# A change to a kernel

A Trainium2 kernel in Tile. Each change is traced through the code before it is run; then its result is given, and at the end why.

## The inputs

From the reference program:

~~~python
D_MODEL = 1024
BATCH = 1
SEQ = 1024
DEPTH = 1
D_CONV = D_MODEL
CONV_A_WIDTH = 3
GDN_HEADS = D_MODEL // 128
HEAD_K = 128
HEAD_V = 128
KEY_DIM = GDN_HEADS * HEAD_K
VAL_DIM = GDN_HEADS * HEAD_V
CONV_QKV_WIDTH = 5
N_DIR = 2
CHUNK = 64
NORM_EPS = 1e-6
L2_EPS = 1e-6
SPLITS = (D_CONV, D_CONV, D_CONV, D_CONV,
          KEY_DIM, KEY_DIM, VAL_DIM, VAL_DIM,
          N_DIR * GDN_HEADS, N_DIR * GDN_HEADS,
          D_MODEL, D_MODEL)
N_IN = sum(SPLITS)
kernel_name = "hybrid_conv_gdn_bidir_adaln"
_drawn_inputs = setup_inputs
def setup_inputs(seed: int = 0) -> dict:
    key = jax.random.key(seed)
    ks = jax.random.split(key, 16)
    f32 = jnp.float32
    x = jax.random.normal(ks[0], (BATCH, SEQ, D_MODEL), f32)
    c = jax.random.normal(ks[1], (BATCH, D_MODEL), f32)
    w_ada = jax.random.normal(ks[2], (DEPTH, D_MODEL, 3 * D_MODEL), f32) * D_MODEL ** -0.5
    b_ada = jax.random.normal(ks[3], (DEPTH, 3 * D_MODEL), f32) * 0.02
    norm_w = 1.0 + 0.01 * jax.random.normal(ks[4], (DEPTH, D_MODEL), f32)
    w_in = jax.random.normal(ks[5], (DEPTH, D_MODEL, N_IN), f32) * D_MODEL ** -0.5
    conv_a_w = jax.random.normal(ks[6], (DEPTH, CONV_A_WIDTH, D_CONV), f32) * CONV_A_WIDTH ** -0.5
    conv_qkv_w = jax.random.normal(ks[7], (DEPTH, CONV_QKV_WIDTH, 2 * KEY_DIM + VAL_DIM), f32) * CONV_QKV_WIDTH ** -0.5
    a_log = jnp.log(jax.random.uniform(ks[8], (DEPTH, N_DIR, GDN_HEADS), f32, 1.0, 16.0))
    dt = jnp.exp(jax.random.uniform(ks[9], (DEPTH, N_DIR, GDN_HEADS), f32,
                                    float(np.log(1e-3)), float(np.log(1e-1))))
    dt_bias = dt + jnp.log(-jnp.expm1(-dt))
    gdn_norm_w = 1.0 + 0.01 * jax.random.normal(ks[10], (DEPTH, HEAD_V), f32)
    w_pa = jax.random.normal(ks[11], (DEPTH, D_CONV, D_MODEL), f32) * D_CONV ** -0.5
    w_pb = jax.random.normal(ks[12], (DEPTH, VAL_DIM, D_MODEL), f32) * VAL_DIM ** -0.5
    w_o = jax.random.normal(ks[13], (DEPTH, D_MODEL, D_MODEL), f32) * D_MODEL ** -0.5
    final_norm_w = 1.0 + 0.01 * jax.random.normal(ks[14], (D_MODEL,), f32)
    return {"x": x, "c": c, "w_ada": w_ada, "b_ada": b_ada, "norm_w": norm_w, "w_in": w_in,
            "conv_a_w": conv_a_w, "conv_qkv_w": conv_qkv_w, "a_log": a_log, "dt_bias": dt_bias,
            "gdn_norm_w": gdn_norm_w, "w_pa": w_pa, "w_pb": w_pb, "w_o": w_o,
            "final_norm_w": final_norm_w}
def setup_inputs(seed=0):
    import zlib
    import numpy as np
    out = dict(_drawn_inputs(seed))
    spreads = {}
    factors = {'norm_w': 5.217, 'gdn_norm_w': 64.0, 'final_norm_w': 33.173, 'a_log': 8.0, 'dt_bias': 8.0}
    for name, (base, spread) in spreads.items():
        noise = np.random.default_rng([zlib.crc32(name.encode()), seed]).standard_normal(out[name].shape)
        drawn = base * np.exp(spread * noise) if base else spread * noise
        out[name] = __import__('jax').numpy.asarray(drawn.astype(out[name].dtype))
    for name, factor in factors.items():
        out[name] = (out[name] * factor).astype(out[name].dtype)
    return out
~~~

## The kernel

This version passes the check below. Parts that the changes do not touch are left out, as marked.

~~~python
from contextlib import ExitStack, contextmanager
import concourse.bass as bass
import concourse.tile as tile
from concourse import mybir
from concourse._compat import with_exitstack
from concourse.masks import make_identity
F32 = mybir.dt.float32
F32R = mybir.dt.float32r
AF = mybir.ActivationFunctionType
ALU = mybir.AluOpType
PSUM = bass.MemoryType.PSUM
DRAM = bass.MemoryType.DRAM
P = 128
T = 1024
KT = 8
H = 8
NC = 8
EPS = 1e-6
# ... lines 19 to 25 stand in the diff
        self.key, self.ready, self.left, self.after = (prio, seq), 0.0, 0, []
class Slot:
    def __init__(self):
        self.read = self.write = self.fill = 0.0
        self.reads, self.writes, self.fills = [], [], []
class Scheduler:
    HOP = 0.1
    def __init__(self, pe):
        self.pe, self.t, self.prio, self.seq = pe, 0.0, 2, 0
        self.where, self.count, self.slots = {}, {}, {}
        self.free, self.queue, self.table, self.waiting = {}, {}, None, 0
        self.done, self.held = set(), set()
    @contextmanager
    def priority(self, n):
        before, self.prio = self.prio, n
        yield
        self.prio = before
    def next_slot(self, pool, tag, bufs):
        return id(pool), tag, self.count.get((id(pool), tag), 0) % bufs
    def place(self, ap, pool, tag, bufs):
        self.where[ap.tensor.name] = self.next_slot(pool, tag, bufs)
        self.count[id(pool), tag] = self.count.get((id(pool), tag), 0) + 1
        return ap
    def parts(self, ap):
        name = ap.tensor.name
        slot = self.where.get(name, name)
# ... lines 52 to 54 left out
        return [self.slots.setdefault((slot, i), Slot()) for i in range(p, p + (ap.shape[0] + 31) // 32)]
# ... lines 56 to 58 left out
    def record(self, engine, issue, outs, ins, cost, extra, table, fill):
        op = Op(engine, issue, cost, extra, table, self.prio, self.seq)
        self.seq += 1
        op.reads = [s for ap in ins for s in self.parts(ap)]
        op.writes = [s for ap in outs for s in self.parts(ap)]
        op.fill = fill
        deps = set()
        for s in op.reads:
            op.ready = max(op.ready, s.write, s.fill)
            deps.update(s.writes, s.fills)
        for s in op.writes:
            op.ready = max(op.ready, s.read, s.fill)
            deps.update(s.reads, s.fills)
            if fill:
                op.ready = max(op.ready, s.write)
                deps.update(s.writes)
        op.left = len(deps)
        for d in deps:
            d.after.append(op)
        for s in op.reads:
            s.reads.append(op)
        for s in op.writes:
            (s.fills if fill else s.writes).append(op)
        self.waiting += 1
        if not op.left:
            self.queue.setdefault(engine, []).append(op)
    def issue(self, op, at):
        load = 1.28 if op.table and op.table != self.table else 0.0
        self.table = op.table or self.table
        op.issue()
        self.free[op.engine] = at + op.cost + load
        end = at + op.cost + load + op.extra + self.HOP
# ... lines 91 to 93 left out
        for s in op.writes:
            if op.fill:
                s.fills.remove(op)
                s.fill = max(s.fill, end)
# ... lines 98 to 100 left out
        for d in op.after:
            d.left -= 1
            d.ready = max(d.ready, end)
            if not d.left:
                self.queue.setdefault(d.engine, []).append(d)
        self.waiting -= 1
    def can(self, outs, ins):
        r = 0.0
        for ap in ins:
            for s in self.parts(ap):
                if s.writes or s.fills:
                    return None
                r = max(r, s.write, s.fill)
        for ap in outs:
            for s in self.parts(ap):
                if s.reads or s.fills:
                    return None
                r = max(r, s.read, s.fill)
        return r
    def ready(self, what, *a):
        if what == "need":
            return 0.0 if a[0] in self.done else None
        if what == "tile":
            return 0.0 if self.clear(self.next_slot(a[0], a[2], a[4])) else None
        if what == "bank":
            slot = self.next_slot(a[0], "b", 2)
            if slot in self.held or not self.clear(slot):
                return None
            r = self.can([], a[2])
            return None if r is None else max([r] + [self.slots[slot, i].read for i in range(4) if (slot, i) in self.slots])
        if what in ("matmul", "transpose"):
            return self.can([a[0]], a[1])
        return 0.0
    def step(self, stream):
        what, a, back = stream[1][0], stream[1][1:], None
        if what == "bank":
            slot = self.next_slot(a[0], "b", 2)
            self.held.add(slot)
            back = self.place(a[0].tile([P, 512], F32, tag="b", name=a[1]), a[0], "b", 2)
        elif what == "tile":
            pool, shape, tag, name, bufs, dtype = a
            back = self.place(pool.tile(shape, dtype, tag=tag, name=name, bufs=bufs), pool, tag, bufs)
# ... lines 143 to 156 stand in the diff
                for s in self.parts(ap):
                    s.read = max(s.read, self.t)
        try:
            stream[1] = stream[0].send(back)
            return True
        except StopIteration:
            return False
    def run(self, streams):
        live = [[g, next(g)] for g in streams]
        while live or self.waiting:
            again = True
            while again:
                again = False
                for s in list(live):
                    while s[1][0] in ("need", "tile", "free", "mark") and self.ready(*s[1]) is not None:
                        again = True
                        if not self.step(s):
                            live.remove(s)
                            break
            best = pick = engine = None
            for e, ops in self.queue.items():
                if ops:
                    at = max(self.free.get(e, 0.0), min(op.ready for op in ops))
                    if best is None or at < best:
                        best, engine = at, e
            first = None
            for s in live:
                r = self.ready(*s[1])
                if r is not None and (first is None or r < first):
                    first, pick = r, s
# ... lines 187 to 201 stand in the diff
                self.issue(op, best)
class Engine:
    def __init__(self, sched, name, engine):
        self._sched, self._name, self._engine = sched, name, engine
    def cost(self, op, outs, ins):
        n = outs[0].free_size() / 1000.0
        if self._name == "dma":
            return max(0.46, min(outs[0].nbytes(), ins[0].nbytes()) / 360e3), 2.2
        if self._name == "act":
            return 0.07 + 0.83 * n + 0.09 * (len(ins) > 1) + 0.09 * (len(outs) > 1), 0.0
        if self._name == "pool":
            return (0.1 + 2.2 * n if "tensor" in op else 0.04 + 0.7 * n), 0.0
        fast = op in ("tensor_copy", "tensor_scalar", "memset") and ins and ins[0].space != PSUM
        return 0.07 + 0.06 * (op == "scalar_tensor_tensor") + (0.52 if fast else 1.04) * n, 0.0
    def __getattr__(self, op):
        real = getattr(self._engine, op)
        def call(*args, **kw):
            aps = [x for x in args if isinstance(x, bass.AP)]
            outs = aps[:1] + [kw[k] for k in ("out", "accum_out") if k in kw]
            ins = aps[1:] + [v for k, v in kw.items() if k not in ("out", "accum_out") and isinstance(v, bass.AP)]
            outs = [o for o in outs if o is not None]
            table = next((x for x in args if x in (AF.Silu, AF.Exp, AF.Sigmoid)), None) if self._name == "act" else None
            cost, extra = self.cost(op, outs, ins)
            self._sched.record(self._name, lambda: real(*args, **kw), outs, ins, cost, extra, table, op == "memset")
        return call
@with_exitstack
def block(ctx: ExitStack, tc: tile.TileContext, x, cT, wada, badaT, nwT, win, wab, cva, cvq,
          alog, dtb, gnw, wpa, wpb, wo, fnw, out, dbg=None):
    nc = tc.nc
    sched = Scheduler(nc.tensor)
    V, S, G, Q = (Engine(sched, n, e) for n, e in (("dve", nc.vector), ("act", nc.scalar), ("pool", nc.gpsimd),
# ... lines 233 to 236 left out
    wp = pool("wp", 2)
    dr = pool("dr", 1, space=DRAM)
    pp = pool("pp", 2, space=PSUM)
    pg = pool("pg", 2, space=PSUM)
    pc = pool("pc", 2, space=PSUM)
    po = pool("po", 2, space=PSUM)
# ... lines 243 to 248 left out
    cvq_t = cp.tile([P, 24, 5], F32, name="cvq_t")
    cva_t = cp.tile([P, 8, 3], F32, name="cva_t")
    gnw_t = cp.tile([P, 1], F32, name="gnw_t")
    sc_t = cp.tile([P, KT], F32, name="sc_t")
    badaT_t = cp.tile([P, 24], F32, name="badaT_t")
# ... lines 254 to 259 left out
    def mm(out, lhsT, rhs, **kw):
        return "matmul", out, (lhsT, rhs), kw
    def tr(out, in_):
        return "transpose", out, (in_, ident), {}
    def get(pl, name, *deps):
        return "bank", pl, name, deps
    def free(ps):
        return "free", ps
    def tile_of(pl, shape, tag, name, bufs, dtype=F32):
        return "tile", pl, shape, tag, name, bufs, dtype
    def urgent():
        return sched.priority(0)
    def kmul(ps, w, k, half):
        wh, wl = (t[:, ch(k)] for t in w)
        sl = ch(half, 512)
# ... lines 275 to 281 stand in the diff
        for q in range(2):
            raw = yield tile_of(wp, [P, 512], "wraw", f"wr_{name}_{q}", 2)
            with sched.priority(1):
                Q.dma_start(raw, src[:, ch(q, 512)])
                S.activation(hi[:, ch(q, 512)], raw, AF.Copy)
                G.tensor_tensor(lo[:, ch(q, 512)], raw, hi[:, ch(q, 512)].bitcast(F32), ALU.subtract)
        weights[name] = hi, lo
        yield "mark", ("w", name)
    def loader(i=0, n=None):
        while n is None or i < n:
            yield "need", ("want", i)
            if wanted[i] is None:
                return
            yield from load_weights(wp, *wanted[i])
            i += 1
    def want(src, name):
        wanted.append(None if src is None else (src, name))
        return "mark", ("want", len(wanted) - 1)
    ctx.enter_context(tc.manual_schedule(engines={nc.tensor.engine}))
    hctx = ctx.enter_context(ExitStack())
    hp = hctx.enter_context(tc.tile_pool(name="hp", bufs=1))
    hhi = [hp.tile([P, T], F32R, name=f"hhi{k}") for k in range(KT)]
    hlo = [hp.tile([P, T], F32R, name=f"hlo{k}") for k in range(KT)]
    gctx = ctx.enter_context(ExitStack())
    gctx.enter_context(tc.manual_schedule(engines={e.engine for e in (nc.vector, nc.scalar, nc.gpsimd, nc.sync)}))
# ... lines 307 to 311 left out
    G.affine_select(out=maskF, in_=maskF, pattern=[[1, P]], compare_op=ALU.is_ge, fill=NEG,
                    base=0, channel_multiplier=-1)
    G.affine_select(out=maskB, in_=maskB, pattern=[[-1, P]], compare_op=ALU.is_ge, fill=NEG,
# ... lines 315 to 320 left out
    rows = gc_.tile([P, 512], F32R, name="rows")
    selc = gc_.tile([P, 64], F32R, name="selc")
    gcm = gc_.tile([P, 16, NC], F32, name="gcm")
    beta = gc_.tile([P, 16, NC], F32, name="beta")
    exps = gc_.tile([P, 3, 16, NC], F32, name="exps")
    negeg = gc_.tile([P, 16, NC], F32, name="negeg")
    eg, esuf, gl = exps[:, 0], exps[:, 1], exps[:, 2]
    with tc.tile_pool(name="st", bufs=1) as st:
        cT_t = st.tile([P, KT], F32, name="cT_t")
# ... lines 330 to 339 stand in the diff
        triB = st.tile([P, P], F32, name="triB")
        G.affine_select(out=triF, in_=ones, pattern=[[1, P]], compare_op=ALU.is_ge, fill=0.0,
                        base=0, channel_multiplier=-1)
        G.affine_select(out=triB, in_=ones, pattern=[[-1, P]], compare_op=ALU.is_ge, fill=0.0,
                        base=0, channel_multiplier=1)
        lowh = st.tile([P, P], F32, name="lowh")
        G.affine_select(out=lowh, in_=ones, pattern=[[0, P]], compare_op=ALU.is_ge, fill=0.0,
                        base=63, channel_multiplier=-1)
        triFc = st.tile([P, P], F32, name="triFc")
        triBc = st.tile([P, P], F32, name="triBc")
        sufF = st.tile([P, P], F32, name="sufF")
        sufB = st.tile([P, P], F32, name="sufB")
        V.tensor_tensor(triFc, triF, lowh, ALU.subtract)
        V.tensor_tensor(sufF, ones, triF, ALU.subtract)
        V.tensor_tensor(sufB, ones, triB, ALU.subtract)
        V.tensor_tensor(triBc, lowh, sufB, ALU.subtract)
        for half in range(2):
            b = 64 * half
            V.tensor_tensor(selc[:, 32 * half : 32 * half + 32], ident[:, b : b + 32],
# ... lines 359 to 370 stand in the diff
        mod = st.tile([P, 16], F32, name="mod")
        wabr = st.tile([P, KT, 32], F32, name="wabr")
        Q.dma_start(wabr, wab)
        wab1 = st.tile([P, KT, P], F32R, name="wab1")
        wab2 = st.tile([P, KT, P], F32R, name="wab2")
        G.memset(wab1.bitcast(F32), 0.0)
        G.memset(wab2.bitcast(F32), 0.0)
        S.activation(wab1[:, :, 0:32], wabr, AF.Copy)
        S.activation(wab2[:, :, 0:32], wabr, AF.Copy)
        V.tensor_tensor(wab1[:, :, 32:64], wabr, wab1[:, :, 0:32].bitcast(F32), ALU.subtract)
# ... lines 381 to 402 stand in the diff
                    if nb % 3 == 2:
                        S.activation(dst, srcp, AF.Copy)
                    else:
# ... lines 406 to 422 stand in the diff
                    V.scalar_tensor_tensor(acc, ws[0][:, d, :], sc_t[:, d : d + 1], acc, ALU.mult, ALU.add)
                t = ws[1]
                for d in range(KT):
# ... lines 426 to 457 stand in the diff
                for half in range(2):
                    banks.append((yield get(pl, f"{name}_{half}")))
            for k in range(KT):
                yield "need", ("h", k)
                for half in range(2):
# ... lines 463 to 472 stand in the diff
            for i in range(2):
                for half in range(2):
                    S.activation(xpads[i][:, 2 + 512 * half : 514 + 512 * half], banks[2 + 2 * i + half], AF.Copy)
# ... lines 476 to 498 stand in the diff
            V.tensor_scalar(beta, beta, 1.0, None, ALU.add)
            V.reciprocal(beta, beta)
            V.scalar_tensor_tensor(ax, xs, -1.0, xs, ALU.mult, ALU.min)
            S.activation(e_, ax, AF.Exp)
            V.tensor_scalar(z_, e_, 2.0, None, ALU.add)
            V.reciprocal(z_, z_)
            V.tensor_tensor(z_, z_, e_, ALU.mult)
            V.tensor_tensor(z2, z_, z_, ALU.mult)
            V.tensor_scalar(pl, z2, 1.0 / 15, None, ALU.mult)
            for o in (13, 11, 9, 7, 5, 3):
                V.scalar_tensor_tensor(pl, pl, 1.0 / o, z2, ALU.add, ALU.mult)
            V.scalar_tensor_tensor(pl, pl, 1.0, z_, ALU.add, ALU.mult)
            V.tensor_scalar(xs, xs, 0.0, None, ALU.max)
            V.scalar_tensor_tensor(xs, pl, 2.0, xs, ALU.mult, ALU.add)
            yield free(abp)
            V.tensor_tensor(g, xs, ea[:, :, None].to_broadcast([P, 16, NC]), ALU.mult)
            tab = yield get(pg, "tab", g)
            gf, gb = (g[:, 8 * d : 8 * d + 8, :].rearrange("p a c -> p (a c)") for d in range(2))
            for i, (mf, mb) in enumerate(((triFc, triBc), (triF, triB), (sufF, sufB), (ones, ones))):
                yield mm(tab[:, 128 * i : 128 * i + 64], mf, gf)
                yield mm(tab[:, 128 * i + 64 : 128 * i + 128], mb, gb)
            V.tensor_copy(gcm.rearrange("p a c -> p (a c)"), tab[:, 0:128])
            S.activation(exps.rearrange("p k a c -> p (k a c)"), tab[:, 128:512], AF.Exp)
            V.tensor_scalar(negeg, eg, -1.0, None, ALU.mult)
# ... lines 523 to 529 stand in the diff
                V.tensor_copy(gpads[0][:, :, o : o + 8], g[:, 0:8, :].rearrange("p a c -> p c a"))
                V.tensor_copy(gpads[1][:, :, o + 8 : o + 16], g[:, 8:16, :].rearrange("p a c -> p c a"))
                V.tensor_copy(gpads[2][:, :, o + 16 : o + 32], eg.rearrange("p a c -> p c a"))
            ps = yield get(pg, "rows_ps", *gpads)
            for half in range(2):
                for cc in range(4):
                    c = 4 * half + cc
                    slot = ps[64 * half : 64 * half + 64, P * cc : P * cc + P]
                    yield mm(slot, gpads[0][:, c, :], triFc, start=True, stop=False)
                    yield mm(slot, gpads[1][:, c, :], triBc, start=False, stop=False)
                    yield mm(slot, gpads[2][:, c, :], ident, start=False, stop=True)
            S.activation(rows, ps, AF.Copy)
# ... lines 542 to 548 stand in the diff
    def big(tag, name, bufs=1):
        return tile_of(gp, [P, T], tag, name, bufs)
    def product_of(name, half):
        ps = yield get(pp, f"pp_{name}_{half}", weights[name][0])
        for k in range(KT):
            yield from kmul(ps, weights[name], k, half)
        return ps
    def conv5(xp, ct, dst):
        V.tensor_scalar(dst, xp[:, 0:T], cvq_t[:, ct, 0:1], None, ALU.mult)
        for j in range(1, 5):
            V.scalar_tensor_tensor(dst, xp[:, j : j + T], cvq_t[:, ct, j : j + 1], dst, ALU.mult, ALU.add)
        S.activation(dst, dst, AF.Silu)
    npad = [0]
    tiles = {}
    def conv(h, name, ct0, tag, bufs, ready=None):
        xp = xpads[npad[0] % 2]
        npad[0] += 1
        for half in range(2):
            if ready is None or ready:
                ps = ready[half] if ready else (yield from product_of(f"{name}{h}", half))
                with urgent():
                    S.activation(xp[:, 2 + 512 * half : 514 + 512 * half], ps, AF.Copy)
                yield free(ps)
        dst = yield big(tag, f"{name}T{h}", bufs)
        conv5(xp, ct0 + h, dst)
        tiles[name, h] = dst
        yield "mark", (name, h)
    def sigmoid(name, j, dst_d):
        xp = xpads[npad[0] % 2]
        npad[0] += 1
        for half in range(2):
            ps = yield from product_of(f"{name}{j}", half)
            with urgent():
                S.activation(xp[:, 2 + 512 * half : 514 + 512 * half], ps, AF.Sigmoid)
            yield free(ps)
        Q.dma_start(dst_d[j], xp[:, 2 : T + 2])
    def silu_z(h):
        sz = yield big("tmp", f"sz{h}", 2)
        for half in range(2):
            ps = yield from product_of(f"z{h}", half)
            with urgent():
                S.activation(sz[:, ch(half, 512)], ps, AF.Silu)
            yield free(ps)
        tiles["z", h] = sz
        yield "mark", ("z", h)
    def sel(i, half):
        return selc[:, i + 32 * half : i + 32 * half + 1].to_broadcast([P, P])
    ghead = {}
    def prep_k(h):
        yield ("need", ("k", h))
        if h >= 2:
            yield ("need", ("chain_e", h - 2))
        kT = tiles["k", h]
        ktok = yield big("ktok", f"ktok{h}", 2)
        kss = yield tile_of(gp, [P, 5, NC], "kss", f"kss{h}", 2)
        cols = yield tile_of(gp, [P, 3, 2, NC], "cols", f"cols{h}", 2)
        junk = yield tile_of(gp, [P, P], "sqj", f"sqj{h}", 1)
        D = []
        for d in range(2):
            D.append((yield big(f"D{d}", f"D{d}_{h}", 2)))
        N = []
# ... lines 610 to 612 left out
        for half in range(2):
# ... lines 614 to 639 left out
        for half in range(2):
# ... lines 641 to 675 left out
    def prep_q(h):
# ... lines 677 to 679 left out
        kT, D, junk = gh["kT"], gh["D"], gh["junk"]
        qT = tiles["q", h]
        qss = yield tile_of(gp, [P, 3, NC], "qss", f"qss{h}", 2)
        qg = [(yield big("qg0", f"qg0_{h}", 2)), qT]
        for half in range(2):
# ... lines 685 to 691 left out
        for half in range(2):
# ... lines 693 to 712 left out
        for half in range(2):
# ... lines 714 to 721 left out
    def chain(h):
# ... lines 723 to 726 left out
        kT, ktok, A, N, N3, Vb, bk, wk = (gh[n] for n in ("kT", "ktok", "A", "N", "N3", "Vb", "bk", "wk"))
# ... lines 728 to 804 left out
        def omul(c, lt, rt):
            first = sum(seen[4 * (c // 4) : 4 * (c // 4) + 4]) == 0
# ... lines 807 to 809 left out
        for n in range(NC):
# ... lines 811 to 823 left out
            for d, c in enumerate(cs):
                yield mm(cb[d][:, 128:256], U[d][:, ch(c)], rr[d])
                if n < NC - 1:
                    with urgent():
                        vw[d] = yield tile_of(gp, [P, P], f"vw{d}", f"vw{h}_{d}_{n}", 1)
                        S.activation(vw[d], cb[d][:, 128:256], AF.Copy, scale=wk[:, d, c : c + 1])
            with urgent():
                for d, c in enumerate(cs):
                    vn[d] = yield tile_of(gp, [P, P], f"vn{d}", f"vn{h}_{d}_{n}", 1)
                    S.activation(vn[d], cb[d][:, 128:256], AF.Copy, scale=bk[:, d, c : c + 1])
            if n < NC - 1:
                for d, c in enumerate(cs):
                    yield mm(cb[d][:, 256:384], ktok[:, ch(c)], vw[d])
                    with urgent():
                        sn = yield tile_of(gp, [P, P], f"S{d}", f"S{h}_{d}_{n}", 2)
                        if n:
                            V.scalar_tensor_tensor(sn, St[d], gl[:, 8 * d + h, c : c + 1], cb[d][:, 256:384],
                                                   ALU.mult, ALU.add)
# ... lines 842 to 846 left out
        for d in range(2):
            yield free(cb[d])
        oss = yield tile_of(gp, [P, 3, NC], "oss", f"oss{h}", 2)
        os_ = vp
        for half in range(2):
            S.activation(os_[:, ch(half, 512)], ob[half], AF.Copy)
            yield free(ob[half])
        for c in range(NC):
            S.activation(junk, os_[:, ch(c)], AF.Square, accum_out=oss[:, 0, c : c + 1])
        V.scalar_tensor_tensor(oss[:, 1], oss[:, 0], 1.0 / 128, qss[:, 1], ALU.mult, ALU.mult)
        V.tensor_scalar(oss[:, 1], oss[:, 1], EPS, None, ALU.add)
# ... lines 858 to 860 left out
        for c in range(NC):
            V.tensor_scalar(os_[:, ch(c)], os_[:, ch(c)], oss[:, 2, c : c + 1], None, ALU.mult)
        yield ("mark", ("chain_e", h))
        yield ("mark", ("chain", h))
    def head_out(h):
        yield ("need", ("chain", h))
        yield ("need", ("z", h))
        sz, os_ = tiles["z", h], ghead[h]["vp"]
        for half in range(2):
            ps = yield get(po, f"otp{h}_{half}", os_)
            for cc in range(4):
                yield tr(ps[:, ch(cc)], os_[:, ch(4 * half + cc)])
            V.scalar_tensor_tensor(sz[:, ch(half, 512)], ps, gnw_t[:, 0:1], sz[:, ch(half, 512)], ALU.mult, ALU.mult)
            yield free(ps)
        Q.dma_start(yb_d[h], sz)
        yield ("mark", ("out", h))
    def fill():
        jobs = []
# ... lines 879 to 886 stand in the diff
        gates = [(G_A + j, f"ga{j}", sigmoid("ga", j, sga_d), []) for j in range(8)]
        gates += [(G_B + j, f"gb{j}", sigmoid("gb", j, sgb_d), []) for j in range(8)]
        def choose():
            if jobs and (not gates or len(gates) <= RESERVE or all(n in sched.done for n in jobs[0][3])):
                return jobs.pop(0)
# ... lines 892 to 899 stand in the diff
            for n in job[3]:
                yield "need", n
            yield "need", ("w", job[1])
# ... lines 903 to 909 stand in the diff
        return pl.tile([P, 512], F32, tag="b", name=name)
    def wtile(src, name):
        with tc.high_priority():
            hi = wp.tile([P, KT * P], F32R, tag="whi", name=f"wh_{name}")
            lo = wp.tile([P, KT * P], F32R, tag="wlo", name=f"wl_{name}")
            for q in range(2):
                raw = wp.tile([P, 512], F32, tag="wraw", name=f"wr_{name}_{q}")
                Q.dma_start(raw, src[:, ch(q, 512)])
                S.activation(hi[:, ch(q, 512)], raw, AF.Copy)
                G.tensor_tensor(lo[:, ch(q, 512)], raw, hi[:, ch(q, 512)].bitcast(F32), ALU.subtract)
        return hi, lo
    def product(w, mhi, mlo, half, name):
        ps = bank(pp, f"pp_{name}_{half}")
        for k in range(KT):
# ... lines 924 to 927 left out
            PE.matmul(ps, wl, mhi[k][:, sl], start=False, stop=k == KT - 1)
# ... lines 929 to 931 left out
    yhi = [yp.tile([P, T], F32R, name=f"yhi{k}") for k in range(KT)]
    ylo = [yp.tile([P, T], F32R, name=f"ylo{k}") for k in range(KT)]
    with tc.tile_pool(name="ap", bufs=2, reuse_waits="tile") as ap:
# ... lines 935 to 938 left out
        for j in range(8):
            xp = axp[j % 2]
            bg = ap.tile([P, T], F32, tag="bg", name=f"bg{j}", bufs=1)
            w = wtile(win[A_BG + j], f"bg{j}")
            for half in range(2):
                ps = product(w, hhi, hlo, half, f"bg{j}")
                with tc.high_priority():
                    S.activation(bg[:, ch(half, 512)], ps, AF.Copy)
            w = wtile(win[A_X + j], f"ax{j}")
            for half in range(2):
                ps = product(w, hhi, hlo, half, f"ax{j}")
                V.tensor_tensor(xp[:, 1 + 512 * half : 513 + 512 * half], ps, bg[:, ch(half, 512)], ALU.mult)
            acc = ap.tile([P, T], F32, tag="acc", name=f"acc{j}", bufs=2)
            V.tensor_scalar(acc, xp[:, 0:T], cva_t[:, j, 0:1], None, ALU.mult)
            for i in range(1, 3):
                V.scalar_tensor_tensor(acc, xp[:, i : i + T], cva_t[:, j, i : i + 1], acc, ALU.mult, ALU.add)
            w = wtile(win[A_CG + j], f"cg{j}")
            for half in range(2):
                ps = product(w, hhi, hlo, half, f"cg{j}")
                V.tensor_tensor(acc[:, ch(half, 512)], ps, acc[:, ch(half, 512)], ALU.mult)
            sz = ap.tile([P, T], F32, tag="az", name=f"az{j}", bufs=1)
            w = wtile(win[A_Z + j], f"az{j}")
            for half in range(2):
                ps = product(w, hhi, hlo, half, f"az{j}")
                with tc.high_priority():
                    S.activation(sz[:, ch(half, 512)], ps, AF.Silu)
            V.tensor_tensor(acc, acc, sz, ALU.mult)
            S.activation(yhi[j], acc, AF.Copy)
            V.tensor_tensor(ylo[j], acc, yhi[j].bitcast(F32), ALU.subtract)
# ... lines 968 to 972 left out
    with tc.tile_pool(name="bs", bufs=2, reuse_waits="tile") as bs:
# ... lines 974 to 995 left out
                raw = wp.tile([P, 512], F32, tag="wraw", name=f"wor{n}_{k}")
# ... lines 997 to 1005 left out
    with tc.tile_pool(name="ms", bufs=1, reuse_waits="tile", side="right") as ms:
# ... lines 1007 to 1020 left out
    ep = ctx.enter_context(tc.tile_pool(name="ep", bufs=1, reuse_waits="tile"))
# ... lines 1022 to 1024 left out
    psm = bank(pc, "psg")
    gcol = ep.tile([P, KT], F32, name="gcol")
    for j in range(8):
        wt = ep.tile([P, KT, P], F32, tag="wadag", name=f"wadag{j}", bufs=3)
# ... lines 1029 to 1032 left out
    for half in range(2):
        ps = bank(pg, f"gbc{half}")
# ... lines 1035 to 1061 left out
def layout(inputs):
    import numpy as np
    def f(name):
        return np.asarray(inputs[name])
# ... lines 1066 to 1071 left out
    wada = f("w_ada")[0]
# ... lines 1073 to 1090 left out
def build(nc, arrays, dbg=None, **kw):
    aps = {n: nc.dram_tensor(f"in_{n}", a.shape, mybir.dt.from_np(a.dtype), kind="ExternalInput").ap()
# ... lines 1093 to 1104 left out
~~~

## The check

Each version is built for the chip and then run in the instruction-level simulator with its race detector on. The run must end, and the outputs must be finite and agree with the reference within bounds. A version can fail by a data race, a semaphore race, a deadlock, NaN or inf, wrong values, a read of memory that it has not written, or a refusal by the build. The simulator fills memory that was never written with NaN and refuses most reads of bytes that still belong to an earlier tile. Tile gives a tile its slot at its first write; tiles of one tag take their slots in the order in which the code first writes them, while other ready work may be reordered; a deadlock over slots is found when the kernel is built. The race detector takes semaphore waits and drains, with what follows from them, as order. Queue order serves between TensorE's matmuls and transposes, except in the row-tile case below; on another engine it does not order a compute instruction's write after an earlier compute instruction's read, whatever the distance. It also counts as data races, when nothing orders them, two engines on one PSUM bank and 32-partition quadrant, reads included; two matmuls from different row tiles of one tiling mode into one bank and quadrant; and two Pool instructions in which different Q7 cores both read or both write the same 16 partitions, the cores being counted from each operand's start partition. A wait on an engine's compute instruction covers its earlier compute instructions. Most reads of SBUF or PSUM bytes last written under another tensor's name are refused, padding included.

## Change 1, to the kernel above

~~~diff
--- before.py
+++ after.py
@@ -19,7 +19,6 @@
 NEG = -1.0e4
 A_BG, A_CG, A_X, A_Z, Q0, K0, V0, Z0, G_A, G_B = (8 * i for i in range(10))
 RESERVE = 8
-PELOG = []
 class Op:
     def __init__(self, engine, issue, cost, extra, table, prio, seq):
         self.engine, self.issue, self.cost, self.extra, self.table = engine, issue, cost, extra, table
@@ -143,14 +142,13 @@
         elif what == "free":
             self.held.discard(self.where[a[0].tensor.name])
         elif what == "mark":
-            self.done.add(a[0]); print("MARK %.1f"%self.t, a[0])
+            self.done.add(a[0])
         elif what in ("matmul", "transpose"):
             out, ins, kw = a
             getattr(self.pe, what)(out, *ins, **kw)
             n = ins[1].free_size() if what == "matmul" else P
             passes = 2 if what == "transpose" else 4 if ins[1].dtype == F32 else 1
-            PELOG.append(self.t)
-            self.t += n * passes / 2400.0 + 0.003
+            self.t += max(n, ins[0].shape[0]) * passes / 2400.0 + 0.003
             for s in self.parts(out):
                 s.write = max(s.write, self.t + self.HOP)
             for ap in ins:
@@ -187,15 +185,10 @@
                     if r <= self.t:
                         break
             if pick is not None and (engine is None or max(self.t, first) < best):
-                if first > self.t + 0.5:
-                    print("JUMP %.1f -> %.1f"%(self.t, first), [(z[0].__name__, z[0].gi_frame.f_locals.get('h'), z[1][0], (z[1][1] if z[1][0]=='need' else getattr(z[1][1],'name','')), self.ready(*z[1])) for z in live if z[1][0]!='need' or z[0].__name__=='fill'])
                 self.t = max(self.t, first)
                 if not self.step(pick):
                     live.remove(pick)
             else:
-                if engine is None:
-                    print("DEAD", self.t, self.waiting)
-                    for z in live: print(z[0].__name__, z[0].gi_frame.f_locals.get('h'), [getattr(q,'name',q) for q in z[1]][:6])
                 assert engine is not None, "streams wait for each other"
                 op = min((op for op in self.queue[engine] if op.ready <= best), key=lambda op: op.key)
                 self.queue[engine].remove(op)
@@ -275,7 +268,7 @@
         yield mm(ps, wh, hhi[k][:, sl], start=k == 0, stop=False)
         yield mm(ps, wh, hlo[k][:, sl], start=False, stop=False)
         yield mm(ps, wl, hhi[k][:, sl], start=False, stop=k == KT - 1)
-    weights, wanted = {}, []
+    weights, wanted, early = {}, [], {}
     def load_weights(pl, src, name, tag="w"):
         hi = yield tile_of(pl, [P, KT * P], f"{tag}hi", f"wh_{name}", 2, F32R)
         lo = yield tile_of(pl, [P, KT * P], f"{tag}lo", f"wl_{name}", 2, F32R)
@@ -330,10 +323,9 @@
         nw_t = st.tile([P, KT], F32, name="nw_t")
         alog_t = st.tile([P, 16], F32, name="alog_t")
         dtb_t = st.tile([P, 16], F32, name="dtb_t")
-        for t, src in ((cT_t, cT), (badaT_t, badaT), (nw_t, nwT), (cvq_t, cvq), (cva_t, cva), (gnw_t, gnw)):
-            Q.dma_start(t, src)
-        Q.dma_start(alog_t, alog.to_broadcast([P, 16]))
-        Q.dma_start(dtb_t, dtb.to_broadcast([P, 16]))
+        with urgent():
+            Q.dma_start(cT_t, cT)
+            S.activation(sc_t, cT_t, AF.Silu)
         ones = st.tile([P, P], F32, name="ones")
         G.memset(ones, 1.0)
         triF = st.tile([P, P], F32, name="triF")
@@ -359,12 +351,8 @@
                             ident[:, b + 32 : b + 64], ALU.add)
         selab = st.tile([64, 32], F32, name="selab")
         V.tensor_tensor(selab, ident[0:64, 0:32], ident[0:64, 32:64], ALU.add)
-        S.activation(sc_t, cT_t, AF.Silu)
         ea = st.tile([P, 16], F32, name="ea")
-        S.activation(ea, alog_t, AF.Exp)
-        V.tensor_scalar(ea, ea, -1.0, None, ALU.mult)
         bp1 = st.tile([P, KT], F32, name="bp1")
-        V.tensor_scalar(bp1, badaT_t[:, 8:16], 1.0, None, ALU.add)
         ones_c = ones[:, 0:1]
         xnT = st.tile([P, KT, T], F32, name="xnT")
         junk = st.tile([P, T], F32, name="junk")
@@ -381,22 +369,28 @@
         def norm_x():
             xts = []
             def load(t):
-                xt = yield tile_of(st, [P, T], "xt", f"xt{t}", 4)
+                xt = yield tile_of(st, [P, T], "xt", f"xt{t}", 8)
                 xts.append(xt)
-                rs = yield tile_of(st, [P, 4], "rs", f"rs{t}", 4)
+                rs = yield tile_of(st, [P, 4], "rs", f"rs{t}", 8)
                 with urgent():
                     Q.dma_start(xt, x[0, ch(t), :])
                     S.activation(junk, xt, AF.Square, accum_out=rs[:, 0:1])
                     V.tensor_scalar(rs[:, 1:2], rs[:, 0:1], 1.0 / T, EPS, ALU.mult, ALU.add)
                     G.tensor_tensor(rs[:, 2:3], rs[:, 1:2], neg_half[:, 0:1], ALU.pow)
                     V.tensor_scalar(xt, xt, rs[:, 2:3], None, ALU.mult)
-            for t in range(4):
+            for t in range(8):
                 yield from load(t)
+            for t, src in ((badaT_t, badaT), (nw_t, nwT), (cvq_t, cvq), (cva_t, cva), (gnw_t, gnw)):
+                Q.dma_start(t, src)
+            Q.dma_start(alog_t, alog.to_broadcast([P, 16]))
+            Q.dma_start(dtb_t, dtb.to_broadcast([P, 16]))
+            V.tensor_scalar(bp1, badaT_t[:, 8:16], 1.0, None, ALU.add)
+            yield "mark", "x loads"
             nb = 0
             for t in range(8):
                 xt = xts[t]
                 for q in range(2):
-                    ps = yield get((pg, pp, pc, po)[nb % 4], f"xtp{t}_{q}", xt)
+                    ps = yield get((pp, pc, po)[nb % 3], f"xtp{t}_{q}", xt)
                     for k in range(4):
                         yield tr(ps[:, ch(k)], xt[:, ch(4 * q + k)])
                     dst, srcp = xnT[:, 4 * q : 4 * q + 4, ch(t)], ps.rearrange("p (k t) -> p k t", k=4)
@@ -406,17 +400,20 @@
                         V.tensor_copy(dst, srcp)
                     yield free(ps)
                     nb += 1
-                if t + 4 < 8:
-                    yield from load(t + 4)
+                yield "mark", ("x", t)
             yield "mark", "x"
         def modulate():
-            accs = []
+            yield "need", "x loads"
+            loaded = {}
+            psm = yield get(pg, "psm")
             def load(k):
                 ws = []
                 for j, col in ((0, 8 + k), (1, k)):
-                    wt = yield tile_of(st, [P, KT, P], "wada", f"wada{k}_{j}", 4)
+                    if k < 4:
+                        yield "need", ("x", 2 * k + j)
+                    wt = yield tile_of(st, [P, T], "xt", f"wada{k}_{j}", 8)
                     Q.dma_start(wt, wada[col])
-                    ws.append(wt)
+                    ws.append(wt.rearrange("p (d c) -> p d c", d=KT))
                 acc = yield tile_of(st, [P, P], "acc", f"acc{k}", 3)
                 V.tensor_scalar(acc, ws[0][:, 0, :], sc_t[:, 0:1], None, ALU.mult)
                 for d in range(1, KT):
@@ -426,32 +423,36 @@
                     S.activation(t[:, d, :], t[:, d, :], AF.Copy, scale=sc_t[:, d : d + 1])
                 for n in (4, 2, 1):
                     G.tensor_tensor(t[:, 0:n], t[:, 0:n], t[:, n : 2 * n], ALU.add)
-                accs.append((acc, t[:, 0]))
+                loaded[k] = acc, t[:, 0]
             for k in range(2):
                 yield from load(k)
-            yield "need", "x"
-            psm = yield get(pg, "psm")
             for k in range(KT):
                 if k + 2 < KT:
                     yield from load(k + 2)
                 for j in range(2):
-                    yield mm(psm[:, 2 * k + j : 2 * k + j + 1], accs[k][j], ones[:, 0:1])
-                V.scalar_tensor_tensor(mod[:, 2 * k : 2 * k + 1], psm[:, 2 * k : 2 * k + 1], bp1[:, k : k + 1],
-                                       nw_t[:, k : k + 1], ALU.add, ALU.mult)
-                V.tensor_tensor(mod[:, 2 * k + 1 : 2 * k + 2], psm[:, 2 * k + 1 : 2 * k + 2],
-                                badaT_t[:, k : k + 1], ALU.add)
-                xk = xnT[:, k, :]
-                V.tensor_scalar(xk, xk, mod[:, 2 * k : 2 * k + 1], mod[:, 2 * k + 1 : 2 * k + 2], ALU.mult, ALU.add)
-                S.activation(hhi[k], xk, AF.Copy)
-                V.tensor_tensor(hlo[k], xk, hhi[k].bitcast(F32), ALU.subtract)
+                    col = psm[:, 2 * k + j : 2 * k + j + 1]
+                    yield mm(col, loaded[k][j], ones[:, 0:1])
+                with urgent():
+                    V.scalar_tensor_tensor(mod[:, 2 * k : 2 * k + 1], psm[:, 2 * k : 2 * k + 1], bp1[:, k : k + 1],
+                                           nw_t[:, k : k + 1], ALU.add, ALU.mult)
+                    V.tensor_tensor(mod[:, 2 * k + 1 : 2 * k + 2], psm[:, 2 * k + 1 : 2 * k + 2],
+                                    badaT_t[:, k : k + 1], ALU.add)
+                yield "mark", ("mod", k)
+            yield free(psm)
+        def hidden():
+            yield "need", "x"
+            for k in range(KT):
+                yield "need", ("mod", k)
+                with urgent():
+                    xk = xnT[:, k, :]
+                    V.tensor_scalar(xk, xk, mod[:, 2 * k : 2 * k + 1], mod[:, 2 * k + 1 : 2 * k + 2], ALU.mult, ALU.add)
+                    S.activation(hhi[k], xk, AF.Copy)
+                    V.tensor_tensor(hlo[k], xk, hhi[k].bitcast(F32), ALU.subtract)
                 yield "mark", ("h", k)
-            yield free(psm)
         abTs = []
         def first_products():
             for n, name in ((K0, "k0"), (Q0, "q0")):
                 yield from load_weights(st, win[n], name, "f")
-            yield want(win[V0], "v0")
-            yield want(win[K0 + 1], "k1")
             yield "need", "x"
             banks = []
             for pl, name in ((po, "ab"), (pc, "k0"), (pp, "q0")):
@@ -463,10 +464,14 @@
                     sl = ch(half, 512)
                     yield mm(banks[half], wab1[:, k, :], hhi[k][:, sl], start=k == 0, stop=False)
                     yield mm(banks[half], wab2[:, k, :], hlo[k][:, sl], start=False, stop=k == KT - 1)
+                if k == 4:
+                    yield want(win[V0], "v0")
+                if k == 6:
+                    yield want(win[K0 + 1], "k1")
                 for i, name in ((2, "k0"), (4, "q0")):
                     for half in range(2):
                         yield from kmul(banks[i + half], weights[name], k, half)
-            abT = yield tile_of(st, [P, T], "xt", "abT", 4)
+            abT = yield tile_of(st, [P, T], "xt", "abT", 8)
             abTs.append(abT[0:64])
             for half in range(2):
                 V.tensor_copy(abT[0:64, ch(half, 512)], banks[half][0:64, :])
@@ -476,23 +481,28 @@
             for ps in banks:
                 yield free(ps)
             yield "mark", "ab"
-        v0 = []
-        def next_product():
+        def next_products():
             yield "need", "ab"
-            yield "need", ("w", "v0")
-            for half in range(2):
-                ps = yield get(pp, f"v0_{half}")
-                v0.append(ps)
-                for k in range(KT):
-                    yield from kmul(ps, weights["v0"], k, half)
+            for name, pl in (("v0", pc), ("k1", po)):
+                yield "need", ("w", name)
+                early[name] = []
+                for half in range(2):
+                    ps = yield get(pl, f"{name}_{half}")
+                    early[name].append(ps)
+                    for k in range(KT):
+                        yield from kmul(ps, weights[name], k, half)
+                if name == "v0":
+                    yield want(win[Q0 + 1], "q1")
         def decays():
             yield "need", "ab"
+            S.activation(ea, alog_t, AF.Exp)
+            V.tensor_scalar(ea, ea, -1.0, None, ALU.mult)
             abT = abTs[0]
             abp = yield get(pg, "abp", abT)
             for c in range(NC):
                 yield mm(abp[:, 32 * c : 32 * c + 32], abT[:, P * c : P * c + P], selab)
             abv = abp[:, 0:256].rearrange("p (c d) -> p d c", c=NC)
-            sp = (yield tile_of(st, [P, T], "xt", "sp", 4)).rearrange("p (i a c) -> p i a c", i=8, c=NC)
+            sp = (yield tile_of(st, [P, T], "xt", "sp", 8)).rearrange("p (i a c) -> p i a c", i=8, c=NC)
             xs, ax, e_, z_, z2, pl, g = (sp[:, i] for i in range(7))
             V.tensor_tensor(xs, abv[:, 0:16, :], dtb_t[:, :, None].to_broadcast([P, 16, NC]), ALU.add)
             S.activation(beta, abv[:, 16:32, :], AF.Exp, scale=-1.0)
@@ -523,7 +533,7 @@
             yield free(tab)
             gpads = []
             for i in range(3):
-                gpad = yield tile_of(st, [P, T], "xt", f"gpad{i}", 4)
+                gpad = yield tile_of(st, [P, T], "xt", f"gpad{i}", 8)
                 gpads.append(gpad[:, 0:512].rearrange("p (c k) -> p c k", c=NC))
                 G.memset(gpads[i], 0.0)
             for o in (0, 32):
@@ -542,7 +552,7 @@
             for b in (32, 96):
                 V.tensor_tensor(rows[b : b + 32], ps[b : b + 32, :], rows[b : b + 32].bitcast(F32), ALU.subtract)
             yield free(ps)
-        sched.run([norm_x(), modulate(), first_products(), decays(), next_product(), loader(0, 2)])
+        sched.run([modulate(), hidden(), norm_x(), first_products(), decays(), next_products(), loader(0, 3)])
     gp = gctx.enter_context(tc.tile_pool(name="gp", bufs=1, reuse_waits="tile"))
     E2 = gp.tile([P, 32, 32], F32, name="E2")
     et2 = gp.tile([P, 256], F32, name="et2")
@@ -879,8 +889,9 @@
         for h in range(H):
             if h > 1:
                 jobs.append((K0 + h, f"k{h}", conv(h, "k", 8, "kT", 3), [("chain_e", h - 3)] if h >= 3 else []))
+            if h > 1:
+                jobs.append((Q0 + h, f"q{h}", conv(h, "q", 0, "qT", 3), [("chain_e", h - 3)] if h >= 3 else []))
             if h:
-                jobs.append((Q0 + h, f"q{h}", conv(h, "q", 0, "qT", 3), [("chain_e", h - 3)] if h >= 3 else []))
                 jobs.append((V0 + h, f"v{h}", conv(h, "v", 16, "tmp", 2), [("pq", h - 1)]))
                 jobs.append((Z0 + h - 1, f"z{h - 1}", silu_z(h - 1), [("out", h - 2)] if h > 1 else []))
         jobs.append((Z0 + H - 1, f"z{H - 1}", silu_z(H - 1), [("out", H - 2)]))
@@ -892,8 +903,9 @@
             return gates.pop(0) if gates else None
         yield from conv(0, "k", 8, "kT", 3, [])
         yield from conv(0, "q", 0, "qT", 3, [])
-        yield from conv(0, "v", 16, "tmp", 2, v0)
-        job = K0 + 1, "k1", conv(1, "k", 8, "kT", 3), []
+        yield from conv(0, "v", 16, "tmp", 2, early["v0"])
+        yield from conv(1, "k", 8, "kT", 3, early["k1"])
+        job = Q0 + 1, "q1", conv(1, "q", 0, "qT", 3), []
         while job:
             after = choose()
             yield want(*((win[after[0]], after[1]) if after else (None, None)))
@@ -903,7 +915,7 @@
             yield from job[2]
             job = after
     sched.run([chain(h) for h in range(H)] + [head_out(h) for h in range(H)]
-              + [f(h) for h in range(H) for f in (prep_k, prep_q)] + [fill(), loader(2)])
+              + [f(h) for h in range(H) for f in (prep_k, prep_q)] + [fill(), loader(3)])
     gctx.close()
     V, S, G, Q, PE = nc.vector, nc.scalar, nc.gpsimd, nc.sync, nc.tensor
     def bank(pl, name):
~~~

### Trace

1. The hunks in order:
- `PELOG` and the prints go; the PE time estimate becomes `max(n, ins[0].shape[0])`.
- A dict `early` is added.
- `cT` still loads up front, with `sc_t` computed right after it; the other constants of these hunks move into `norm_x`, and `ea` moves into `decays`.
- Tags `xt` and `rs` go to 8 buffers, and all 8 x tiles load first. Transposes use pp, pc and po only, with new marks `"x loads"` and `("x", t)`.
- `modulate` takes its wada tiles from tag `xt`, holds `psm` in pg early, and marks `("mod", k)`. The new `hidden` applies mod.
- `want` calls move to k == 4 and k == 6. `next_products` puts v0 in pc and k1 in po, and wants q1.
- The loader becomes `loader(0, 3)`, then `loader(3)`. `fill` consumes `early` and starts its loop at q1.

2. Scheduler edits. `PELOG` had one printed use, which is removed with it. The new time term affects only `self.t`, hence order. For a bank, a matmul or a transpose, `step` runs only after `can` returns a number, and `can` tests pending operations rather than durations. Tile still derives the semaphores.

3. Space. Tag `xt` had 4 × 4096 B and `wada` had 4 × 8 × 128 × 4 = 4 × 4096 B. Now `xt` alone has 8 × 4096 B = 32 KiB, the same sum. `rs` grows by four tiny tiles. No new large tile appears.

4. Moved constants: is any read before its write is recorded? `sc_t` is recorded right after `cT_t`. `bp1` follows the `badaT_t` DMA inside `norm_x`. `nw_t`, `bp1` and `badaT_t` are next read in `modulate`, behind `yield "need", "x loads"`, which is marked after those records. `alog_t` and `dtb_t` are read in `decays` after `"ab"`, far later. `ea` is written there before the `g` product reads it. `cvq_t`, `cva_t` and `gnw_t` are read in the main phase. Every write precedes its reader in recording order.

5. Tag `xt`, first trips. x tiles take counts 0..7, slots 0..7. `clear` sees only recorded operations, so could wada0_0 (count 8, slot 0) be placed before the transposes of xt0 are issued? `if k < 4: yield "need", ("x", 2 * k + j)` asks for mark ("x", 0), and `yield "mark", ("x", t)` follows both banks of transposes. For k = 3, j = 1 it asks for ("x", 7), slot 7. The eight gates cover the eight slots.

6. Tag `xt`, later trips. wada4_0 is count 16, slot 0, formerly wada0_0. Its vector readers are recorded at load, but the `mm` on `t[:, 0]` comes later. load(4) runs at loop k = 2, after the `mm` pairs of k = 0 and 1, so wada0_1 is finished with. Last: load(7) at loop 5 reuses the slots of k = 3, whose `mm` ran at loop 3. Tag `acc` with 3 buffers: acc3 reuses acc0 at loop 1, after loop 0's `mm`. acc7 reuses acc4 at loop 5, after loop 4's. No tile is overwritten with a reader still unrecorded.

7. After those, abT is count 24, slot 0; sp takes slot 1; the gpads take slots 2, 3 and 4. abT is asked for after ("h", 7), which needs ("mod", 7), hence all sixteen wada tiles. sp's first write depends on abp, which reads abT, and the gpads come after `get(pg, "tab", g)`. The first writes of this tag stay in that order.

8. Does the early wada load make a cycle? `norm_x` never needs mod. Its transposes need pp, pc and po banks, which it frees itself. `modulate` holds pg slot 0; `norm_x` no longer touches pg, and `decays` takes pg slot 1 for abp. `tab` takes slot 0 after `yield free(psm)`. `first_products` needs six banks only after `"x"`, and `hidden` needs `"x"` and `("mod", k)`. The waits run one way.

9. psm sharing. PE writes column 2k+j while VectorE may read earlier columns of the same bank. `can` refuses a matmul with pending reads on the output's slot, and Tile serializes engine pairs within a bank. Each column is one complete product, so clearing the bank's written-bits loses nothing: the Trainium skill's PSUM page says `first_mm` clears bits and leaves data.

10. `hidden` reads `mod` after its writes were recorded, and `xnT` after `"x"`, so the recorded dependencies cover both. `hhi[k]` and `hlo[k]` are recorded before mark ("h", k); the matmul `can` then waits for their issue.

11. The wada DMA: `Q.dma_start(wt, wada[col])` now has a [128, 1024] destination where it was [128, 8, 128]. Is the source shape still acceptable? The `wada` layout lines are left out, and the Trainium skill does not say that both views must have one rank. The bytes per partition, 4096, and their order (d outer, c inner) agree through `wt.rearrange("p (d c) -> p d c", d=KT)`. This remains an open builder question, not a shown fault.

12. Weights. `wanted` indices are v0 = 0, k1 = 1, q1 = 2. `loader(0, 3)` loads them into wp slots 0, 1, 0. q1 is wanted only after all 48 v0 matmuls (2 × 8 × 3) were issued, so slot 0 has no unrecorded reader. `loader(3)` then takes the first `want` of `fill`, index 3, slot 1. k1's matmuls ran in the first run, which ends only when every stream is finished. `need ("w", "q1")` is already met. The indices line up.

13. Held banks. v0 needs both pc banks, which `first_products` frees before `"ab"`; k1 needs both po banks, also freed there. They stay held into the main run. `fill` releases them through `conv(0, "v", ..., early["v0"])` and `conv(1, "k", ..., early["k1"])`, and neither carries a `need`. tmp has 2 buffers and kT has 3, and these are tmp's first tile and kT's second, so neither blocks. `chain` wanting pc or po waits only for those copies, so that wait ends. `early` is read when `fill` runs, after it is filled.

14. Job order. The list drops q1, which `fill` now starts itself: q1, v1, z0, k2, q2. kT still holds at most three, and k3 waits on ("chain_e", 0). No new tag order arises.

15. Legality. The moved operations keep their engines: Pool adds stay on SBUF, `scalar_tensor_tensor` has one PSUM input, and no matmul output exceeds a bank. Values are the same sums in the same order.

16. Weighing: no fault follows from the printed lines. The riskiest new access is wada in the xt slots, closed by the `("x", 2 * k + j)` gate and, for k ≥ 4, by load(k) following the `mm` of k − 3. The open point is the shape of the wada DMA, which could end only in a build refusal. The forecast is a pass.

Verdict before the run: it passes the check (chance of passing: 77 in 100).

### Result

The version passed the check.

## Why change 1 passed

A near version deadlocked:

~~~text
DeadlockException: Deadlock detected!
Tile wr_ga0_0_981 (needed by I-999, InstDMACopy from kernel.py::224) is waiting for a slot of tag 'wraw' of pool 'wp' (bufs=2); all of that tag's slots are held by wr_q1_0_770, wr_q1_1_771.
Tile wh_q1_768 (needed by I-779, InstActivation from kernel.py::224) is waiting for a slot of tag 'whi' of pool 'wp' (bufs=2); all of that tag's slots are held by wh_k1_729, wh_v0_663.
If the tiles on a line above must be live at the same time, raise bufs= for their tag or give some of them another tag.
  line 1119, in kernel: build(nc, arrays, schedule_with_timeline_sim=True)
  line 1112, in build: with tile.TileContext(nc, **kw) as tc:
~~~

From that version to this one:

~~~diff
--- before.py
+++ after.py
@@ -20,5 +20,4 @@
 A_BG, A_CG, A_X, A_Z, Q0, K0, V0, Z0, G_A, G_B = (8 * i for i in range(10))
 RESERVE = 8
-PELOG = []
 class Op:
     def __init__(self, engine, issue, cost, extra, table, prio, seq):
@@ -144,5 +143,5 @@
             self.held.discard(self.where[a[0].tensor.name])
         elif what == "mark":
-            self.done.add(a[0]); print("MARK %.1f"%self.t, a[0])
+            self.done.add(a[0])
         elif what in ("matmul", "transpose"):
             out, ins, kw = a
@@ -187,13 +186,8 @@
                         break
             if pick is not None and (engine is None or max(self.t, first) < best):
-                if first > self.t + 0.5:
-                    print("JUMP %.1f -> %.1f"%(self.t, first), [(z[0].__name__, z[0].gi_frame.f_locals.get('h'), z[1][0], (z[1][1] if z[1][0]=='need' else getattr(z[1][1],'name','')), self.ready(*z[1])) for z in live if z[1][0]!='need' or z[0].__name__=='fill'])
                 self.t = max(self.t, first)
                 if not self.step(pick):
                     live.remove(pick)
             else:
-                if engine is None:
-                    print("DEAD", self.t, self.waiting)
-                    for z in live: print(z[0].__name__, z[0].gi_frame.f_locals.get('h'), [getattr(q,'name',q) for q in z[1]][:6])
                 assert engine is not None, "streams wait for each other"
                 op = min((op for op in self.queue[engine] if op.ready <= best), key=lambda op: op.key)
@@ -487,5 +481,4 @@
             for ps in banks:
                 yield free(ps)
-            yield want(win[Q0 + 1], "q1")
             yield "mark", "ab"
         def next_products():
@@ -499,4 +492,6 @@
                     for k in range(KT):
                         yield from kmul(ps, weights[name], k, half)
+                if name == "v0":
+                    yield want(win[Q0 + 1], "q1")
         def decays():
             yield "need", "ab"
~~~

The sharpest risk is the two-slot tag `whi`/`wlo` in `wp`. In the first run the loads rotate v0, k1, q1, so q1 takes v0's slots. The planner's `clear`, whose lines are left out, presumably goes by the lists of `Slot`, which hold recorded operations only. Matmuls are not recorded but issued when their stream steps, so it would not see v0 matmuls still to come.

What keeps it right is `if name == "v0":` followed by `yield want(win[Q0 + 1], "q1")`, after both halves of v0's products. The loader's `"need", ("want", i)` then holds q1 back until v0's last reader stands in the program.

The near version put that `want` before `yield "mark", "ab"`, while `next_products` starts with `yield "need", "ab"`. q1's load could thus be placed ahead of v0's matmuls. Its message fits: `wh_q1_768`, needed by the InstActivation I-779, finds the slots held by `wh_k1_729` and `wh_v0_663`, and `wr_q1_0_770` and `wr_q1_1_771` stay unread, blocking `wr_ga0_0_981`.

Likely the ScalarE stream, kept in order by `manual_schedule`, stops at I-779 ahead of work that v0's products wait for, directly or through TensorE's order; the message does not name that link. The rule comes from the message and the code: a slot frees only after all readers of its tile.

On a chip. No chip run of this version is shown, and a pass in the simulator leaves that open.

The trace in hindsight. The forecast was right. Step 12 decided it: "q1 is wanted only after all 48 v0 matmuls" recounts as 2 halves × 8 × 3, and q1 does return to v0's slot 0. It closes the exact hazard of the near version, though step 16 ranked the `xt` reuse as riskier. The `xt` counts also recount: 8 x tiles, 16 wada tiles, then abT at count 24. The pass settles the doubt in step 11 over the wada DMA's shapes, which rested on left-out layout lines. It settles the bank waits of steps 8 and 13, partly behind left-out chain lines, for this build.

To carry over. When a prefetch request is moved in a kernel with a fixed issue order whose planner deals slots in rotation, as here, count which slot of its tag the planner gives it, and check that every reader of the tile last in that slot is issued before the request.
